# A change to a kernel

A Trainium2 kernel in Tile for eight cores. Each change is traced through the code before it is run; then its result is given, and at the end why.

## The inputs

From the reference program:

~~~python
D_MODEL = 2048
BATCH = 1
SEQ = 512
DEPTH = 1
MIX_WIDTH = D_MODEL
SSM_WIDTH = D_MODEL // 2
CONV_WIDTH = MIX_WIDTH - SSM_WIDTH
SSM_CH_PER_GROUP = 16
SSM_GROUPS = SSM_WIDTH // SSM_CH_PER_GROUP
SSM_STATE = 64
IN_WIDTH = SSM_WIDTH + 2 * CONV_WIDTH
CONV_K = 31
N_EXPERT_GROUPS = 4
EXPERTS_PER_GROUP = 8
N_EXPERTS = N_EXPERT_GROUPS * EXPERTS_PER_GROUP
EXPERT_TOP_K = 2
EXPERT_HIDDEN = D_MODEL // 8
PLE_DIM = 256
DEEPNORM_ALPHA = (2 * DEPTH) ** 0.25
DEEPNORM_BETA = (8 * DEPTH) ** -0.25
LN_EPS = 1e-5
LAMBDA_RE_MAX = -1e-4
DT_MIN = 1e-3
DT_MAX = 1e-1
kernel_name = 'hymba_s5_conformer_hmoe_deepnorm'
_first_inputs = setup_float32
_narrow_inputs = setup_float32
~~~

The reference program's inputs, by name, type and shape, before any split over the cores:

~~~text
x: bfloat16 [1, 512, 2048]
p: bfloat16 [1, 1, 512, 256]
w_in: bfloat16 [1, 2048, 3072]
b_in: bfloat16 [1, 3072]
lam_re: bfloat16 [1, 64, 64]
lam_im: bfloat16 [1, 64, 64]
log_dt: bfloat16 [1, 64]
ssm_b_re: bfloat16 [1, 64, 64, 16]
ssm_b_im: bfloat16 [1, 64, 64, 16]
ssm_c_re: bfloat16 [1, 64, 16, 64]
ssm_c_im: bfloat16 [1, 64, 16, 64]
ssm_d: bfloat16 [1, 1024]
w_glu: bfloat16 [1, 1024, 1024]
b_glu: bfloat16 [1, 1024]
w_dw: bfloat16 [1, 31, 1024]
b_dw: bfloat16 [1, 1024]
conv_ln_g: bfloat16 [1, 1024]
conv_ln_b: bfloat16 [1, 1024]
w_o: bfloat16 [1, 2048, 2048]
b_o: bfloat16 [1, 2048]
ln1_g: bfloat16 [1, 2048]
ln1_b: bfloat16 [1, 2048]
w_rg: bfloat16 [1, 2048, 4]
b_rg: bfloat16 [1, 4]
w_re: bfloat16 [1, 2048, 32]
b_re: bfloat16 [1, 32]
w_gate: bfloat16 [1, 32, 2048, 256]
w_up: bfloat16 [1, 32, 2048, 256]
w_down: bfloat16 [1, 32, 256, 2048]
ln2_g: bfloat16 [1, 2048]
ln2_b: bfloat16 [1, 2048]
w_p: bfloat16 [1, 256, 2048]
w_pg: bfloat16 [1, 2048, 2048]
b_pg: bfloat16 [1, 2048]
ln3_g: bfloat16 [1, 2048]
ln3_b: bfloat16 [1, 2048]
~~~

## The kernel

This version passes the check below. Parts that the changes do not touch are left out, as marked.

~~~python
import math
import concourse.bass as bass
from concourse import mybir
from concourse.kernels.custom_comms.mesh import (
    tile_mesh_allgather_device,
    tile_mesh_alltoall_device,
)
BF = mybir.dt.bfloat16
F32 = mybir.dt.float32
FR = mybir.dt.float32r
I32 = mybir.dt.int32
U16 = mybir.dt.uint16
A = mybir.AluOpType
ACT = mybir.ActivationFunctionType
X = mybir.AxisListType.X
G = [list(range(8))]
ALL = ("core_a", "core_b", "hbm")
ALPHA = 2.0 ** 0.25
EPS = 1e-5
ORD = {mybir.EngineType.PE, mybir.EngineType.DVE, mybir.EngineType.Activation, mybir.EngineType.SP}
MAGIC = 12582912.0
def sync_dep():
    return mybir.DependencyInfo(mybir.DependencyClass.Sync, mybir.DependencyReason.DATA)
# ... lines 24 to 40 left out
def kernel(tc, ins, outs):
    nc = tc.nc
    out = outs[0]
    V, S, T, P = nc.vector, nc.scalar, nc.tensor, nc.gpsimd
    with tc.sbuf_pool(name="sb", bufs=1) as sb, tc.psum_pool(name="ps", bufs=8) as psp, tc.manual_schedule(engines=ORD):
        pid = nc.partition_id()
        def bank():
            return psp.tile([128, 512], F32, name="bank", tag="bank")
        def reg(tag, kb, name):
            return sb.tile([128, int(kb * 512)], BF, name=name, tag=tag)
        def carver(tag, kb, name):
            t = reg(tag, kb, name)
            at = [0]
            def carve(shape, dtype, parts=128):
                n = 1
                for d in shape:
                    n *= d
                nb = n * (2 if dtype == BF else 4)
                lo = at[0]
                at[0] += (nb + 31) // 32 * 32
                assert at[0] <= kb * 1024, (name, at[0])
                ap = t[0:parts, lo // 2:(lo + nb) // 2]
                if dtype != BF:
                    ap = ap.bitcast(dtype)
                if len(shape) > 1:
                    ax = " ".join("abcde"[:len(shape)])
                    ap = ap.rearrange(f"p ({ax}) -> p {ax}", **{"abcde"[i]: shape[i] for i in range(len(shape))})
                return ap
            return carve
        e0, e1 = carver("GU0", 16, "e0"), carver("DN0", 8, "e1")
        xw = carver("XW", 3.25, "xw")
        m5 = carver("M5", 5, "m5")
        def cp(i, o, in_):
            if i % 2:
                S.copy(o, in_)
            else:
                V.tensor_copy(o, in_)
        x_sb = reg("C", 16, "x_sb")
        xv = x_sb[:].rearrange("p (t d) -> p t d", t=4)
        for t in range(4):
            nc.sync.dma_start(out=xv[:, t, :], in_=ins["x"][0, t * 128:(t + 1) * 128, :])
        identf = sb.tile([128, 128], F32, name="identf")
        V.memset(identf[:], 0.0)
        P.affine_select(out=identf[:], in_=identf[:], compare_op=A.not_equal, fill=1.0, base=0, pattern=[[-1, 128]], channel_multiplier=1)
        ident = sb.tile([128, 128], BF, name="ident")
        V.tensor_copy(ident[:], identf[:])
        iot = sb.tile([128, 128], F32, name="iot")
        P.iota(iot[:], pattern=[[1, 128]], base=0, channel_multiplier=0, allow_small_or_imprecise_dtypes=True)
        prW = e1([128], BF, 33)
        prL = e1([128], BF, 12)
        prB = e1([128], BF, 27)
        S.dma_start(
            out=prL[8:12, :].rearrange("j (g p) -> j g p", g=2),
            in_=ins["log_dt"].rearrange("o (j g) -> (o j) g", g=2).unsqueeze(2).to_broadcast([4, 2, 64]),
        )
        S.dma_start(out=prL[0:4, :], in_=ins["lam_re"].rearrange("o (j g) p -> (o j) (g p)", g=2))
        S.dma_start(out=prL[4:8, :], in_=ins["lam_im"].rearrange("o (j g) p -> (o j) (g p)", g=2))
        S.dma_start(out=prW[0:31, :], in_=ins["w_dw"][0])
        S.dma_start(out=prW[31:32, :], in_=ins["b_dw"][:, :])
        S.dma_start(out=prW[32:33, :], in_=ins["ssm_d"][:, :])
        bm = e1([2, 4, 16], BF)
        P.dma_start(out=bm[:, 0], in_=ins["ssm_b_re"][0].rearrange("(j g) p c -> (g p) j c", g=2))
        P.dma_start(out=bm[:, 1], in_=ins["ssm_b_im"][0].rearrange("(j g) p c -> (g p) j c", g=2))
# ... lines 104 to 116 left out
        def big(o, in_, after=None):
            i = nc.sync.dma_start(out=o, in_=in_)
            if len(inflight) >= 3:
                tc.add_manual_dep(i.ins, inflight[-3].ins.name, sync_dep())
            if after is not None:
                tc.add_manual_dep(i.ins, after.ins.name, sync_dep())
            inflight.append(i)
            return i
# ... lines 125 to 134 left out
        rvec = sb.tile([16, 1024], BF, name="rvec")
        brow = sb.tile([1, 36], BF, name="brow")
# ... lines 137 to 139 left out
        for i, n in enumerate(("b_o", "ln1_g", "ln1_b", "ln2_g", "ln2_b", "b_pg", "ln3_g", "ln3_b")):
            smalls.append((rvec[2 * i:2 * i + 2, :], ins[n].rearrange("o (h d) -> (o h) d", h=2)))
            if i == 2:
# ... lines 143 to 145 left out
                smalls.append((wr[:, :, 4:36], ins["w_re"][0].rearrange("(k p) e -> p k e", p=128)))
        def wload(dst, src, q):
            for k in range(4):
                big(dst[:, k], src[:, q * 4 + k, :])
                for _ in range(2):
                    if smalls:
                        o, n = smalls.pop(0)
                        nc.sync.dma_start(out=o, in_=n)
        wo = []
        for q in range(4):
            wq = reg(f"A{q}", 16, f"wo{q}")
            wqv = wq[:].rearrange("p (k f) -> p k f", k=4)
            if q < 2:
                wload(wqv, ins["w_o"][0].rearrange("(k p) f -> p k f", p=128), (q + 2) % 4)
            wo.append(wqv)
        wo = [wo[2], wo[3], wo[0], wo[1]]
        ones = sb.tile([128, 1], F32, name="ones")
        V.memset(ones[:], 1.0)
        oner = sb.tile([128, 1], FR, name="oner")
        V.tensor_copy(oner[:], ones[:])
        oneb = sb.tile([128, 1], BF, name="oneb")
        V.tensor_copy(oneb[:], ones[:])
        mh = sb.tile([128, 1], F32, name="mh")
        V.memset(mh[:], -0.5)
        onesr = oner[:].to_broadcast([128, 128])
        onesb = oneb[:].to_broadcast([128, 128])
        gmask = sb.tile([128, 2], F32, name="gmask")
        gi = sb.tile([128, 2], I32, name="gi")
        P.iota(gi[:], pattern=[[0, 2]], base=0, channel_multiplier=1)
        V.tensor_scalar(gi[:, 0:1], gi[:, 0:1], 4, 1, A.logical_shift_right, A.bitwise_and)
        V.tensor_copy(gmask[:, 1:2], gi[:, 0:1])
        V.tensor_scalar(gmask[:, 0:1], gmask[:, 1:2], -1.0, 1.0, A.mult, A.add)
        hp = e0([544], FR)
        V.tensor_scalar(hp[:, 0:30], identf[:, 0:30], 0.0, None, A.mult)
        bmm = e1([2, 4, 2, 16], BF)
        V.memset(bmm, 0.0)
        KT = e0([4, 128], BF)
        V.memset(KT, 0.0)
        ST_ = e0([2, 4, 130], BF)
        V.memset(ST_[:, :, :, 0:1], 0.0)
        xT = reg("GU2", 16, "xT")
        xTv = xT[:].rearrange("p (k t) -> p k t", k=16)
        def xblock(t, kh, eng):
            bb = bank()[:].bitcast(BF)
            for k in range(8):
                T.transpose(bb[:, k * 128:(k + 1) * 128], xv[:, t, (kh * 8 + k) * 128:(kh * 8 + k + 1) * 128], ident[:])
            cp(eng, xTv[:, kh * 8:kh * 8 + 8, t * 128:(t + 1) * 128], bb.rearrange("p (k t) -> p k t", k=8))
        pc = sb.tile([128, 72], F32, name="pc")
        def cols(src, n, lo):
            bb = bank()[:].bitcast(BF)
            T.transpose(bb[:, 0:n], src, ident[0:n, 0:n])
            V.tensor_copy(pc[:, lo:lo + n], bb[:, 0:n])
        def dg(lo, hi):
            for k in range(lo, hi):
                V.tensor_scalar(diag[:, k, :], identf[:], pc[:, 12 + k:13 + k], None, A.mult)
        diag = sb.tile([128, 31, 128], FR, name="diag", tag="GU3", padded_shape=[128, 32, 128])
# ... lines 202 to 204 left out
        sm = sb.tile([128, 64], F32, name="sm")
# ... lines 206 to 218 left out
        NT = 133
        ph = sb.tile([128, 4, 2, NT], F32, name="ph", tag="DN1", padded_shape=[128, 4, 2, 256])
        rr = sb.tile([128, 4, 2, NT], F32, name="rr", tag="DN2", padded_shape=[128, 4, 2, 256])
        mg = sb.tile([128, 4, 5], F32, name="mg")
# ... lines 223 to 237 left out
        tab = sb.tile([128, 4, 2, NT], F32, name="tab", tag="DN3", padded_shape=[128, 4, 2, 256])
# ... lines 239 to 241 left out
        pwr = sb.tile([128, 2, 4, 5], F32, name="pwr")
# ... lines 243 to 257 left out
        qd = sb.tile([128, 2, 4, 4], F32, name="qd")
        tq = sb.tile([128, 4, 4], F32, name="tq")
# ... lines 260 to 274 left out
        CT = e1([2, 4, 32], BF)
# ... lines 276 to 280 left out
        wk = sb.tile([128, 4096], F32, name="wk", tag="D")
        w1 = wk[:, 2048:2560].rearrange("p (d j c) -> p d j c", d=4, j=4)
        w2 = wk[:, 2560:3072].rearrange("p (d j c) -> p d j c", d=4, j=4)
        BM = e0([2, 4, 4, 32], BF)
        CL = e0([2, 4, 4, 32], BF)
        def bcd(src, ri, lo):
            return src[:, ri, :, lo:lo + 4].rearrange("p j d -> p d j").unsqueeze(3).to_broadcast([128, 4, 4, 32])
        def bcm(ri, m):
            return m[:, ri].unsqueeze(1).to_broadcast([128, 4, 4, 32])
# ... lines 290 to 298 left out
        def zcol(c):
            zb[c] = bank()
            for k in range(16):
                T.matmul(zb[c][:], lhsT=winv[:, c, k, :], rhs=xTv[:, k, :], start=(k == 0), stop=(k == 15))
# ... lines 303 to 305 left out
        hb = sb.tile([128, 3], F32, name="hb")
        V.tensor_scalar(hb[:], pc[:, 45:48], 0.5, None, A.mult)
        lnh = sb.tile([128, 16], F32, name="lnh")
# ... lines 309 to 317 left out
        BT = e0([4, 2, 128], BF)
# ... lines 319 to 339 left out
        BU = wk[:, 1024:2048].rearrange("p (r j t) -> p r j t", r=2, j=4)
# ... lines 341 to 352 left out
        R = wk[:, 2048:3072].rearrange("p (r j t) -> p r j t", r=2, j=4)
# ... lines 354 to 371 left out
        Q = wk[:, 0:1024].rearrange("p (r j t) -> p r j t", r=2, j=4)
# ... lines 373 to 393 left out
        T.matmul(ybv, lhsT=dd, rhs=uv, start=False, stop=True, skip_group_check=True)
# ... lines 395 to 399 left out
        pairm = sb.tile([128, 128], F32, name="pairm")
# ... lines 401 to 403 left out
        pdiff = sb.tile([128, 128], F32, name="pdiff")
        V.tensor_scalar(pdiff[:], identf[:], 2.0, None, A.mult)
        V.tensor_sub(pdiff[:], pdiff[:], pairm[:])
        tval = sb.tile([128, 8], F32, name="tval")
        P.iota(tval[0:64, :], pattern=[[0, 8]], base=-63, channel_multiplier=1, allow_small_or_imprecise_dtypes=True)
        P.iota(tval[64:128, :], pattern=[[64, 8]], base=-448, channel_multiplier=0, allow_small_or_imprecise_dtypes=True)
        ltri = sb.tile([64, 2, 64], BF, name="ltri")
        V.memset(ltri[:], 1.0)
        P.affine_select(out=ltri[:], in_=ltri[:], compare_op=A.is_gt, fill=0.0, base=0, pattern=[[0, 2], [1, 64]], channel_multiplier=-1)
        bb = bank()[:].bitcast(BF)
        for k in range(2):
            T.transpose(bb[:, k * 64:(k + 1) * 64], pown[:, k * 128:(k + 1) * 128], ident[0:64, 0:64])
        pT = sb.tile([128, 2, 64], BF, name="pT")
        V.tensor_copy(pT[:].rearrange("p k t -> p (k t)"), bb[:, 0:128])
        for q in range(2):
            for k in range(4):
                big(wo[q][:, k], ins["w_o"][0].rearrange("(k p) f -> p k f", p=128)[:, 4 * q + k, :], after=gelu if q == k == 0 else None)
                for _ in range(2):
                    if smalls:
                        o, n = smalls.pop(0)
                        nc.sync.dma_start(out=o, in_=n)
        gu, dn = [], []
        for e in range(4):
            g_ = reg(f"GU{e}", 16, f"gu{e}")
            gv = g_[:].rearrange("p (k f) -> p k f", k=16)
            for q in range(2):
                ks = slice(q * 8, q * 8 + 8)
                i = big(gv[:, ks, 0:256], ins["w_gate"][0, e].rearrange("(k p) f -> p k f", p=128)[:, ks])
                if (e, q) == (2, 0):
                    held = i
                big(gv[:, ks, 256:512], ins["w_up"][0, e].rearrange("(k p) f -> p k f", p=128)[:, ks])
            d_ = reg(f"DN{e}", 8, f"dn{e}")
            dv = d_[:].rearrange("p (k f) -> p k f", k=2)
            for q in range(2):
                big(dv[:, q], ins["w_down"][0, e].rearrange("(k p) f -> p k f", p=128)[:, q])
            gu.append(gv)
            dn.append(dv)
        def rsqrt(o, v, tmp):
            V.tensor_scalar(o.bitcast(I32), v.bitcast(I32), -0.5, 1597463007.0, A.mult, A.add)
            V.tensor_scalar(v, v, -0.5, None, A.mult)
            for _ in range(3):
                V.tensor_mul(tmp, o, o)
                V.tensor_mul(tmp, tmp, v)
                V.scalar_tensor_tensor(o, tmp, 1.5, o, A.add, A.mult)
        cf = s3([8, 64], FR)
        V.tensor_copy(cf[:], cvr[:])
        b4 = bank()
        for k in range(8):
            T.matmul(b4[:, 0:64], lhsT=onesr, rhs=cf[:, k, :], start=(k == 0), stop=(k == 7))
        mu = s3([64], F32)
        V.tensor_scalar(mu[:], b4[:, 0:64], 1.0 / 1024, None, A.mult)
        xc = s3([8, 64], F32)
        V.tensor_sub(xc[:], cvr[:], mu[:].unsqueeze(1).to_broadcast([128, 8, 64]))
        sq = s3([8, 64], FR)
        S.activation(sq[:], xc[:], ACT.Square)
        zr = s3([8, 64], BF)
        S.copy(zr, zf)
        b5 = bank()
        b5v = b5[:].rearrange("p (m t) -> p m t", m=8)
        def glu(lo, hi):
            for m in range(lo, hi):
                for k in range(8):
                    T.matmul(b5v[:, m, :], lhsT=wgluv[:, k, m * 128:(m + 1) * 128], rhs=zr[:, k, :], start=(k == 0), stop=(k == 7))
        glu(0, 4)
        b6 = bank()
        for k in range(8):
            T.matmul(b6[0:64, 0:2], lhsT=sq[:, k, :], rhs=oner[:].to_broadcast([128, 2]), start=(k == 0), stop=(k == 7))
        vv = s3([2], F32)
        V.tensor_scalar(vv[0:64, 0:1], b6[0:64, 0:1], 1.0 / 1024, EPS, A.mult, A.add)
        P.tensor_tensor(vv[0:64, 1:2], vv[0:64, 0:1], mh[0:64], A.pow)
        V.tensor_mul(xc, xc, lnh[:, 0:8].unsqueeze(2).to_broadcast([128, 8, 64]))
        T.matmul(b4[:, 64:128], lhsT=vv[0:64, 1:2].to_broadcast([64, 128]), rhs=identf[0:64, 0:64], start=True, stop=True)
        glu(4, 8)
        th = s3([8, 64], F32)
        mix = m5([24, 64], BF)
        for q in range(2):
            g4 = slice(4 * q, 4 * q + 4)
            V.tensor_mul(xc[:, g4], xc[:, g4], b4[:, 64:128].unsqueeze(1).to_broadcast([128, 4, 64]))
            V.tensor_add(xc[:, g4], xc[:, g4], lnh[:, 8 + 4 * q:12 + 4 * q].unsqueeze(2).to_broadcast([128, 4, 64]))
            S.activation(th[:, g4], xc[:, g4], ACT.Tanh)
        for q in range(2):
            g4 = slice(4 * q, 4 * q + 4)
            V.scalar_tensor_tensor(xc[:, g4], th[:, g4], 1.0, xc[:, g4], A.add, A.mult)
            S.copy(mix[:, 8 + 4 * q:12 + 4 * q], xc[:, g4])
            V.tensor_sub(mix[:, 16 + 4 * q:20 + 4 * q], xc[:, g4], mix[:, 8 + 4 * q:12 + 4 * q])
        gx = s3([8, 64], F32)
        V.tensor_scalar(zf, zf, 0.5, None, A.mult)
        V.tensor_add(gx, b5v, pc[:, 64:72].unsqueeze(2).to_broadcast([128, 8, 64]))
        S.activation(gx, gx, ACT.Tanh, scale=0.5)
        V.scalar_tensor_tensor(mix[:, 0:8, :], gx, 1.0, zf, A.add, A.mult)
        def vec(i, last=True):
            r = []
            for c in range(2):
                b = bank()
                for h in range(2):
                    T.matmul(b[h * 64:h * 64 + 64, :], lhsT=ident[0:16, 2 * i + h:2 * i + h + 1].to_broadcast([16, 64]), rhs=rvec[:, c * 512:(c + 1) * 512], start=True, stop=last, tile_position=(0, h * 64), skip_group_check=True)
                r.append(b)
            return r
        st = sb.tile([128, 16], F32, name="st")
        bns = sb.tile([128, 2, 6], F32, name="bns")
        def stats(r, c):
            V.bn_stats(bns[:, c, :], r[:, c * 512:(c + 1) * 512])
        def layernorm(r, gb_, bb_, o, done):
            V.bn_aggr(st[:, 0:2], bns[:].rearrange("p c s -> p (c s)"))
            b = bank()
            T.matmul(b[:, 0:2], lhsT=pairm[:], rhs=st[:, 0:2], start=True, stop=True)
            T.matmul(b[:, 2:3], lhsT=pdiff[:], rhs=st[:, 0:1], start=True, stop=True)
            V.tensor_scalar(st[:, 2:5], b[:, 0:3], 0.5, None, A.mult)
            V.scalar_tensor_tensor(st[:, 5:6], st[:, 4:5], st[:, 4:5], st[:, 3:4], A.mult, A.add)
            V.tensor_scalar(st[:, 6:7], st[:, 5:6], EPS, None, A.add)
            P.tensor_tensor(st[:, 7:8], st[:, 6:7], mh[:], A.pow)
            for c in range(2):
                q = slice(c * 512, (c + 1) * 512)
                V.scalar_tensor_tensor(r[:, q], r[:, q], st[:, 2:3], gb_[c][:], A.subtract, A.mult)
            for c in range(2):
                q = slice(c * 512, (c + 1) * 512)
                V.scalar_tensor_tensor(o(c), r[:, q], st[:, 7:8], bb_[c][:], A.mult, A.add)
                done(c)
        yo = vec(0, False)
        for c, seq in ((0, range(8, 24)), (0, range(8)), (1, range(8, 24)), (1, range(8))):
            for i in seq:
                kb = i if i < 16 else i - 8
                for h in range(2):
                    T.matmul(yo[c][h * 64:h * 64 + 64, :], lhsT=mix[:, i, :], rhs=wo[kb // 4][:, kb % 4, h * 1024 + c * 512:h * 1024 + c * 512 + 512], start=False, stop=(i == 7), tile_position=(0, h * 64), skip_group_check=True)
        l1 = carver("A0", 16, "l1")
        r1 = l1([1024], F32)
        for c in range(2):
            V.scalar_tensor_tensor(r1[:, c * 512:(c + 1) * 512], xown[:, c * 512:(c + 1) * 512], ALPHA, yo[c][:], A.mult, A.add)
# ... lines 532 to 536 left out
        hrecv = sb.tile([128, 2, 2, 8, 256], BF, name="hrecv", tag="C")
        htb = [None, None]
        def hcast(c):
            q = slice(c * 512, (c + 1) * 512)
            S.copy(hhi[:, q], hf[:, q])
            htb[c] = bank()[:].bitcast(BF)
            for k in range(4):
                T.transpose(htb[c][:, k * 128:(k + 1) * 128], hhi[:, c * 512 + k * 128:c * 512 + (k + 1) * 128], ident[:])
# ... lines 545 to 564 left out
        lg = sb.tile([128, 36], F32, name="lg")
        V.tensor_copy(lg[:], lb[:, 0:36])
        rt = sb.tile([128, 24], F32, name="rt")
# ... lines 568 to 570 left out
        em = sb.tile([128, 4, 8], F32, name="em")
        V.scalar_tensor_tensor(em[:], rt[:, 7:11].unsqueeze(2).to_broadcast([128, 4, 8]), 1e30, lg[:, 4:36].rearrange("p (g e) -> p g e", g=4), A.mult, A.add)
        S.activation(rt[:, 2:6], lg[:, 0:4], ACT.Exp, bias=rt[:, 1:2], scale=1.0, accum_out=rt[:, 6:7])
        emf = em[:].rearrange("p g e -> p (g e)")
        V.max(rt[:, 12:20], emf)
        V.tensor_scalar(rt[:, 11:12], rt[:, 12:13], -1.0, None, A.mult)
        S.activation(rt[:, 20:21], rt[:, 13:14], ACT.Exp, bias=rt[:, 11:12], scale=1.0)
        ex = sb.tile([128, 32], F32, name="ex")
        S.activation(ex[:], emf, ACT.Exp, bias=rt[:, 11:12], scale=1.0)
        V.scalar_tensor_tensor(rt[:, 20:21], rt[:, 20:21], 1.0, rt[:, 6:7], A.add, A.mult)
        V.reciprocal(rt[:, 21:22], rt[:, 20:21])
        V.tensor_scalar(emf, emf, rt[:, 13:14], rt[:, 21:22], A.is_ge, A.mult)
        cw = sb.tile([128, 8, 4], F32, name="cw")
        V.tensor_mul(cw[:].rearrange("p s e -> p (s e)"), ex[:], emf)
        cwr = sb.tile([128, 8, 4], F32, name="cwr")
        tile_mesh_alltoall_device(tc, cwr[:], cw[:], replica_groups=G, stream="x4")
        V.tensor_scalar(hf, hf, ALPHA, None, A.mult)
        mk = sb.tile([128, 8, 4], BF, name="mk")
        mki = V.tensor_scalar(mk[:], cwr[:], 0.0, None, A.is_gt)
        tc.add_manual_dep(held.ins, mki.ins.name, sync_dep())
        pb = bank()
        pbv = pb[:, 0:32].rearrange("p (s e) -> p s e", s=8)
        for s in range(7):
            T.matmul(pbv[:, s + 1:8, :], lhsT=oneb[0:64, :].to_broadcast([64, 128]), rhs=mk[0:64, s, :].unsqueeze(1).to_broadcast([64, 7 - s, 4]), start=(s == 0), stop=False, skip_group_check=True)
        T.matmul(pb[:, 0:32], lhsT=ltri[:].rearrange("k d t -> k (d t)"), rhs=mk[0:64].rearrange("p s e -> p (s e)"), start=False, stop=True, skip_group_check=True)
        pos = sb.tile([128, 8, 4], F32, name="pos")
        V.tensor_scalar(pos[:], mk[:], -4096.0, 4096.0, A.mult, A.add)
        V.tensor_add(pos[:], pos[:], pbv)
        rt3 = carver("D", 16, "rt3")
        pi = rt3([32], I32)
        plf, phf = rt3([32], I32), rt3([32], I32)
        A16, B8 = rt3([8, 4, 16], BF), rt3([8, 4, 8], BF)
        iotb = rt3([128], BF)
        V.tensor_copy(iotb, iot[:])
        SW, SWT = rt3([8, 2, 128], BF), rt3([16, 128], BF)
        rep16 = rt3([128], F32, 16)
        V.tensor_copy(rep16.rearrange("p (r q) -> p r q", q=16), identf[0:16, 0:16].unsqueeze(1).to_broadcast([16, 8, 16]))
        V.tensor_copy(pi, pos[:].rearrange("p s e -> p (s e)"))
        V.tensor_scalar(plf, pi, 15, None, A.bitwise_and)
        V.tensor_scalar(phf, pi, 4, None, A.logical_shift_right)
        V.tensor_tensor(A16.rearrange("p s e q -> p (s e) q"), iot[:, 0:16].unsqueeze(1).to_broadcast([128, 32, 16]), plf.unsqueeze(2).to_broadcast([128, 32, 16]), A.is_equal)
        b8v = B8.rearrange("p s e q -> p (s e) q")
        V.tensor_tensor(b8v, iot[:, 0:8].unsqueeze(1).to_broadcast([128, 32, 8]), phf.unsqueeze(2).to_broadcast([128, 32, 8]), A.is_equal)
        V.tensor_mul(b8v.rearrange("p (s e) q -> p s (e q)", s=8), b8v.rearrange("p (s e) q -> p s (e q)", s=8), tval[:].unsqueeze(2).to_broadcast([128, 8, 32]))
        ib = bank()
        for e in range(4):
            for s in range(8):
                T.matmul(ib[0:16, e * 8:e * 8 + 8], lhsT=A16[:, s, e, :], rhs=B8[:, s, e, :], start=(s == 0), stop=(s == 7))
        ixf = sb.tile([16, 32], F32, name="ixf")
        V.tensor_scalar(ixf[:], ib[0:16, 0:32], 511.0, 2.0, A.add, A.mult)
        T.matmul(ib[:, 64:96], lhsT=rep16, rhs=ixf[:], start=True, stop=True)
        idx = sb.tile([128, 4, 8], U16, name="idx")
        V.tensor_copy(idx[:].rearrange("p e q -> p (e q)"), ib[:, 64:96])
        hsel = reg("A3", 16, "hsel")
        hsv = hsel[:].rearrange("p (e c h s k) -> p e c h s k", e=4, c=2, h=2, k=4)
        for e in range(4):
            for c in range(2):
                for h in range(2):
                    P.indirect_copy(
                        out=hsv[:, e, c, h].rearrange("p s k -> p (s k)").bitcast(F32).rearrange("p (s k) -> p s k", k=2),
                        data=hrecv[:, c, h].rearrange("p r f -> p (r f)").bitcast(F32).rearrange("p (t k) -> p t k", k=2),
                        idxs=idx[:, e, :], i_know_this_is_slow=True)
        posh = sb.tile([128, 8, 2], F32, name="posh")
        cwh = sb.tile([128, 8, 2], F32, name="cwh")
        for h in range(2):
            V.tensor_copy(posh[h * 64:h * 64 + 64], pos[h * 64:h * 64 + 64, :, 2 * h:2 * h + 2])
            V.tensor_copy(cwh[h * 64:h * 64 + 64], cwr[h * 64:h * 64 + 64, :, 2 * h:2 * h + 2])
        for s in range(8):
            for e in range(2):
                V.tensor_scalar(SW[:, s, e, :], iotb, posh[:, s, e:e + 1], cwh[:, s, e:e + 1], A.is_equal, A.mult)
        xw2 = carver("XW", 3.25, "xw2")
        at = xw2([256], F32)
        ab2, aT2 = [xw2([256], BF) for _ in range(2)], [xw2([2, 128], BF) for _ in range(2)]
        gbs = {}
        def gateup(e):
            gbs[e] = bank()
            n = 0
            for c in range(2):
                for h in range(2):
                    for k in range(4):
                        T.matmul(gbs[e][:], lhsT=hsv[:, e, c, h, :, k], rhs=gu[e][:, h * 8 + c * 4 + k, :], start=(n == 0), stop=(n == 15))
                        n += 1
        def act(e):
            gb = gbs[e]
            S.activation(at, gb[:, 0:256], ACT.Tanh, scale=0.5)
            V.scalar_tensor_tensor(at, at, 1.0, gb[:, 0:256], A.add, A.mult)
            V.scalar_tensor_tensor(ab2[e % 2], at, 0.5, gb[:, 256:512], A.mult, A.mult)
        def atrans(e):
            bb = bank()[:].bitcast(BF)
            for k in range(2):
                T.transpose(bb[:, k * 128:(k + 1) * 128], ab2[e % 2][:, k * 128:(k + 1) * 128], ident[:])
            V.tensor_copy(aT2[e % 2].rearrange("p k t -> p (k t)"), bb[:, 0:256])
        def down(e):
            for c in range(4):
                db = bank()
                for k in range(2):
                    T.matmul(db[:], lhsT=aT2[e % 2][:, k, :], rhs=dn[e][:, k, c * 512:(c + 1) * 512], start=(k == 0), stop=(k == 1))
                cp(c, yev[:, e, c * 512:(c + 1) * 512], db[:])
        def swt(q):
            bb = bank()[:].bitcast(BF)
            for k in range(8):
                T.transpose(bb[:, k * 128:(k + 1) * 128], SW.rearrange("p s e f -> p (s e) f")[:, q * 8 + k, :], ident[:])
            S.copy(SWT[:, q * 8:q * 8 + 8, :].rearrange("p k t -> p (k t)"), bb)
        gateup(0)
        ye = reg("GU0", 16, "ye")
        yev = ye[:].rearrange("p (e d) -> p e d", e=4)
        swt(0)
        swt(1)
        act(0)
        for e in range(4):
            if e < 3:
                gateup(e + 1)
            atrans(e)
            if e < 3:
                act(e + 1)
            down(e)
        send = sb.tile([128, 4, 8, 256], BF, name="send", tag="GU2")
        erecv = sb.tile([128, 4, 8, 256], BF, name="erecv", tag="GU1")
        def scatter(c):
            for s2 in range(4):
                b = bank()
                for sp in range(2):
                    s = s2 * 2 + sp
                    for e in range(4):
                        for h in range(2):
                            T.matmul(b[h * 64:h * 64 + 64, sp * 256:sp * 256 + 256], lhsT=SWT[:, s * 2 + e % 2, (e // 2) * 64:(e // 2) * 64 + 64], rhs=yev[:, e, h * 1024 + c * 256:h * 1024 + c * 256 + 256], start=(e == 0), stop=(e == 3), tile_position=(0, h * 64), skip_group_check=True)
                cp(s2, send[:, c, s2 * 2:s2 * 2 + 2, :].rearrange("p s f -> p (s f)"), b[:])
            tile_mesh_alltoall_device(tc, erecv[:, c], send[:, c], replica_groups=G, stream="x5" + str(c))
        wg = []
        for q in range(4):
            wq = reg(f"A{q}", 16, f"wpg{q}")
            wqv = wq[:].rearrange("p (k f) -> p k f", k=4)
            for k in range(4):
                big(wqv[:, k], ins["w_pg"][0].rearrange("(k p) f -> p k f", p=128)[:, q * 4 + k, :])
            wg.append(wqv)
        wp = reg("DN0", 8, "wp")
        wpv = wp[:].rearrange("p (k f) -> p k f", k=2)
        for k in range(2):
            big(wpv[:, k], ins["w_p"][0].rearrange("(k p) f -> p k f", p=128)[:, k])
        l2, l3 = carver("GU3", 16, "l2"), carver("DN3", 8, "l3")
        r1, scr, h2, h2b, sg = l2([1024], F32), l2([1024], BF), l2([1024], F32), l2([1024], BF), l2([1024], F32)
        pw, ob, h2T = l3([1024], F32), l3([1024], BF), l3([8, 128], BF)
        scatter(0)
        scatter(1)
        scatter(2)
        for c in range(2):
            b = bank()
            for k in range(2):
                for h in range(2):
                    T.matmul(b[h * 64:h * 64 + 64, :], lhsT=pT[:, k, :], rhs=wpv[:, k, h * 1024 + c * 512:h * 1024 + c * 512 + 512], start=(k == 0), stop=(k == 1), tile_position=(0, h * 64), skip_group_check=True)
            V.tensor_scalar(pw[:, c * 512:(c + 1) * 512], b[:], 0.5, None, A.mult)
        scatter(3)
        def combine(c):
            b = bank()
            for q in range(2):
                for s in range(8):
                    T.matmul(b[:, q * 256:q * 256 + 256], lhsT=ident[:], rhs=erecv[:, 2 * c + q, s, :], start=(s == 0), stop=(s == 7))
            V.tensor_add(r1[:, c * 512:(c + 1) * 512], b[:], hf[:, c * 512:(c + 1) * 512])
            stats(r1, c)
        combine(0)
        gb_, bb_ = vec(3), vec(4)
        combine(1)
        htb = [None, None]
        def h2cast(c):
            q = slice(c * 512, (c + 1) * 512)
            S.copy(h2b[:, q], h2[:, q])
            htb[c] = bank()[:].bitcast(BF)
            for k in range(4):
                T.transpose(htb[c][:, k * 128:(k + 1) * 128], h2b[:, c * 512 + k * 128:c * 512 + (k + 1) * 128], ident[:])
        layernorm(r1, gb_, bb_, lambda c: h2[:, c * 512:(c + 1) * 512], h2cast)
        for c in range(2):
            cp(c, h2T[:, c * 4:c * 4 + 4, :].rearrange("p k t -> p (k t)"), htb[c][:, 0:512])
        gb2 = vec(5, False)
        for c in range(2):
            for k in range(8):
                for hk in range(2):
                    i = hk * 8 + k
                    for h in range(2):
                        T.matmul(gb2[c][h * 64:h * 64 + 64, :], lhsT=h2T[:, k, hk * 64:hk * 64 + 64], rhs=wg[i // 4][:, i % 4, h * 1024 + c * 512:h * 1024 + c * 512 + 512], start=False, stop=(k == 7 and hk == 1), tile_position=(0, h * 64), skip_group_check=True)
            cs_ = slice(c * 512, (c + 1) * 512)
            S.activation(sg[:, cs_], gb2[c][:], ACT.Tanh, scale=0.5)
            V.scalar_tensor_tensor(sg[:, cs_], sg[:, cs_], 1.0, pw[:, cs_], A.add, A.mult)
            V.scalar_tensor_tensor(r1[:, cs_], h2[:, cs_], ALPHA, sg[:, cs_], A.mult, A.add)
            stats(r1, c)
        orecv = sb.tile([128, 2, 8, 512], BF, name="orecv", tag="GU2")
        obv = ob.rearrange("p (c f) -> p c f", c=2)
        def give(c):
            tile_mesh_allgather_device(tc, orecv[:, c], obv[:, c], "R p f -> S p R f", replica_groups=G, stream=str(c) + "x6")
            for h in range(2):
                nc.sync.dma_start(
                    out=out[0].rearrange("(s t) (h c d) -> t h c s d", s=8, h=2, c=2)[:, h, c], in_=orecv[h * 64:h * 64 + 64, c])
        layernorm(r1, vec(6), vec(7), lambda c: obv[:, c], give)
~~~

## The check

Each version is built for the chip and then run in the instruction-level simulator with its race detector on. The run must end, and the outputs must be finite and agree with the reference within bounds. A version can fail by a data race, a semaphore race, a deadlock, NaN or inf, wrong values, a read of memory that it has not written, or a refusal by the build. The simulator fills memory that was never written with NaN and refuses most reads of bytes that still belong to an earlier tile. Tile gives a tile its slot at its first write; tiles of one tag take their slots in the order in which the code first writes them, while other ready work may be reordered; a deadlock over slots is found when the kernel is built.

## Change 1, to the kernel above

~~~diff
--- before.py
+++ after.py
@@ -75,6 +75,10 @@
                 S.copy(o, in_)
             else:
                 V.tensor_copy(o, in_)
+        def warm(n):
+            b = bank()
+            for _ in range(n):
+                T.matmul(b[:], lhsT=ident[:], rhs=ident[:].unsqueeze(1).to_broadcast([128, 4, 128]), start=True, stop=True)
         x_sb = reg("C", 16, "x_sb")
         xv = x_sb[:].rearrange("p (t d) -> p t d", t=4)
         for t in range(4):
@@ -165,6 +169,8 @@
         V.tensor_copy(oner[:], ones[:])
         oneb = sb.tile([128, 1], BF, name="oneb")
         V.tensor_copy(oneb[:], ones[:])
+        zero = sb.tile([128, 1], F32, name="zero")
+        V.memset(zero[:], 0.0)
         mh = sb.tile([128, 1], F32, name="mh")
         V.memset(mh[:], -0.5)
         onesr = oner[:].to_broadcast([128, 128])
@@ -422,22 +428,21 @@
                     if smalls:
                         o, n = smalls.pop(0)
                         nc.sync.dma_start(out=o, in_=n)
-        gu, dn = [], []
-        for e in range(4):
-            g_ = reg(f"GU{e}", 16, f"gu{e}")
-            gv = g_[:].rearrange("p (k f) -> p k f", k=16)
+        gu, dn, held = [], [], []
+        def expert_weights(e):
             for q in range(2):
                 ks = slice(q * 8, q * 8 + 8)
-                i = big(gv[:, ks, 0:256], ins["w_gate"][0, e].rearrange("(k p) f -> p k f", p=128)[:, ks])
+                i = big(gu[e][:, ks, 0:256], ins["w_gate"][0, e].rearrange("(k p) f -> p k f", p=128)[:, ks])
                 if (e, q) == (2, 0):
-                    held = i
-                big(gv[:, ks, 256:512], ins["w_up"][0, e].rearrange("(k p) f -> p k f", p=128)[:, ks])
-            d_ = reg(f"DN{e}", 8, f"dn{e}")
-            dv = d_[:].rearrange("p (k f) -> p k f", k=2)
+                    held.append(i)
+                big(gu[e][:, ks, 256:512], ins["w_up"][0, e].rearrange("(k p) f -> p k f", p=128)[:, ks])
             for q in range(2):
-                big(dv[:, q], ins["w_down"][0, e].rearrange("(k p) f -> p k f", p=128)[:, q])
-            gu.append(gv)
-            dn.append(dv)
+                big(dn[e][:, q], ins["w_down"][0, e].rearrange("(k p) f -> p k f", p=128)[:, q])
+        for e in range(4):
+            gu.append(reg(f"GU{e}", 16, f"gu{e}")[:].rearrange("p (k f) -> p k f", k=16))
+            dn.append(reg(f"DN{e}", 8, f"dn{e}")[:].rearrange("p (k f) -> p k f", k=2))
+            if e < 3:
+                expert_weights(e)
         def rsqrt(o, v, tmp):
             V.tensor_scalar(o.bitcast(I32), v.bitcast(I32), -0.5, 1597463007.0, A.mult, A.add)
             V.tensor_scalar(v, v, -0.5, None, A.mult)
@@ -464,10 +469,12 @@
             for m in range(lo, hi):
                 for k in range(8):
                     T.matmul(b5v[:, m, :], lhsT=wgluv[:, k, m * 128:(m + 1) * 128], rhs=zr[:, k, :], start=(k == 0), stop=(k == 7))
+        warm(5)
         glu(0, 4)
         b6 = bank()
         for k in range(8):
             T.matmul(b6[0:64, 0:2], lhsT=sq[:, k, :], rhs=oner[:].to_broadcast([128, 2]), start=(k == 0), stop=(k == 7))
+        warm(4)
         vv = s3([2], F32)
         V.tensor_scalar(vv[0:64, 0:1], b6[0:64, 0:1], 1.0 / 1024, EPS, A.mult, A.add)
         P.tensor_tensor(vv[0:64, 1:2], vv[0:64, 0:1], mh[0:64], A.pow)
@@ -503,11 +510,13 @@
         bns = sb.tile([128, 2, 6], F32, name="bns")
         def stats(r, c):
             V.bn_stats(bns[:, c, :], r[:, c * 512:(c + 1) * 512])
-        def layernorm(r, gb_, bb_, o, done):
+        def layernorm(r, gb_, bb_, o, done, busy=0):
             V.bn_aggr(st[:, 0:2], bns[:].rearrange("p c s -> p (c s)"))
             b = bank()
             T.matmul(b[:, 0:2], lhsT=pairm[:], rhs=st[:, 0:2], start=True, stop=True)
             T.matmul(b[:, 2:3], lhsT=pdiff[:], rhs=st[:, 0:1], start=True, stop=True)
+            if busy:
+                warm(busy)
             V.tensor_scalar(st[:, 2:5], b[:, 0:3], 0.5, None, A.mult)
             V.scalar_tensor_tensor(st[:, 5:6], st[:, 4:5], st[:, 4:5], st[:, 3:4], A.mult, A.add)
             V.tensor_scalar(st[:, 6:7], st[:, 5:6], EPS, None, A.add)
@@ -587,12 +596,23 @@
         V.tensor_scalar(hf, hf, ALPHA, None, A.mult)
         mk = sb.tile([128, 8, 4], BF, name="mk")
         mki = V.tensor_scalar(mk[:], cwr[:], 0.0, None, A.is_gt)
-        tc.add_manual_dep(held.ins, mki.ins.name, sync_dep())
+        tc.add_manual_dep(held[0].ins, mki.ins.name, sync_dep())
         pb = bank()
         pbv = pb[:, 0:32].rearrange("p (s e) -> p s e", s=8)
         for s in range(7):
             T.matmul(pbv[:, s + 1:8, :], lhsT=oneb[0:64, :].to_broadcast([64, 128]), rhs=mk[0:64, s, :].unsqueeze(1).to_broadcast([64, 7 - s, 4]), start=(s == 0), stop=False, skip_group_check=True)
         T.matmul(pb[:, 0:32], lhsT=ltri[:].rearrange("k d t -> k (d t)"), rhs=mk[0:64].rearrange("p s e -> p (s e)"), start=False, stop=True, skip_group_check=True)
+        kb_ = bank()
+        for s in range(8):
+            T.matmul(kb_[0:1, 0:4], lhsT=oneb[0:64, :], rhs=mk[0:64, s, :], start=(s == 0), stop=(s == 7))
+        cnt = sb.tile([1, 8], I32, name="cnt")
+        cnf = sm[0:1, 48:56]
+        S.copy(cnf[:, 0:4], kb_[0:1, 0:4])
+        send = sb.tile([128, 4, 8, 256], BF, name="send", tag="A1")
+        S.copy(send[:].rearrange("p c s f -> p (c s f)"), zero[:].to_broadcast([128, 8192]))
+        P.tensor_scalar(cnf[:, 4:5], cnf[:, 0:1], cnf[:, 1:2], cnf[:, 2:3], A.max, A.max)
+        P.tensor_scalar(cnf[:, 4:5], cnf[:, 4:5], cnf[:, 3:4], None, A.max)
+        P.tensor_copy(cnt[:, 0:5], cnf[:, 0:5])
         pos = sb.tile([128, 8, 4], F32, name="pos")
         V.tensor_scalar(pos[:], mk[:], -4096.0, 4096.0, A.mult, A.add)
         V.tensor_add(pos[:], pos[:], pbv)
@@ -623,35 +643,27 @@
         V.tensor_copy(idx[:].rearrange("p e q -> p (e q)"), ib[:, 64:96])
         hsel = reg("A3", 16, "hsel")
         hsv = hsel[:].rearrange("p (e c h s k) -> p e c h s k", e=4, c=2, h=2, k=4)
-        for e in range(4):
+        def gather(dst, ix):
             for c in range(2):
                 for h in range(2):
                     P.indirect_copy(
-                        out=hsv[:, e, c, h].rearrange("p s k -> p (s k)").bitcast(F32).rearrange("p (s k) -> p s k", k=2),
+                        out=dst[:, c, h].rearrange("p s k -> p (s k)").bitcast(F32).rearrange("p (s k) -> p s k", k=2),
                         data=hrecv[:, c, h].rearrange("p r f -> p (r f)").bitcast(F32).rearrange("p (t k) -> p t k", k=2),
-                        idxs=idx[:, e, :], i_know_this_is_slow=True)
+                        idxs=ix, i_know_this_is_slow=True)
         posh = sb.tile([128, 8, 2], F32, name="posh")
         cwh = sb.tile([128, 8, 2], F32, name="cwh")
         for h in range(2):
             V.tensor_copy(posh[h * 64:h * 64 + 64], pos[h * 64:h * 64 + 64, :, 2 * h:2 * h + 2])
             V.tensor_copy(cwh[h * 64:h * 64 + 64], cwr[h * 64:h * 64 + 64, :, 2 * h:2 * h + 2])
-        for s in range(8):
-            for e in range(2):
-                V.tensor_scalar(SW[:, s, e, :], iotb, posh[:, s, e:e + 1], cwh[:, s, e:e + 1], A.is_equal, A.mult)
         xw2 = carver("XW", 3.25, "xw2")
         at = xw2([256], F32)
         ab2, aT2 = [xw2([256], BF) for _ in range(2)], [xw2([2, 128], BF) for _ in range(2)]
         gbs = {}
-        def gateup(e):
-            gbs[e] = bank()
-            n = 0
-            for c in range(2):
-                for h in range(2):
-                    for k in range(4):
-                        T.matmul(gbs[e][:], lhsT=hsv[:, e, c, h, :, k], rhs=gu[e][:, h * 8 + c * 4 + k, :], start=(n == 0), stop=(n == 15))
-                        n += 1
-        def act(e):
-            gb = gbs[e]
+        def gumm(b, hh, w, lo=0, hi=4):
+            for n in range(4 * lo, 4 * hi):
+                c, h, k = n // 8, n // 4 % 2, n % 4
+                T.matmul(b[:], lhsT=hh[:, c, h, :, k], rhs=w[:, h * 8 + c * 4 + k, :], start=(n == 0), stop=(n == 15))
+        def act(gb, e):
             S.activation(at, gb[:, 0:256], ACT.Tanh, scale=0.5)
             V.scalar_tensor_tensor(at, at, 1.0, gb[:, 0:256], A.add, A.mult)
             V.scalar_tensor_tensor(ab2[e % 2], at, 0.5, gb[:, 256:512], A.mult, A.mult)
@@ -660,6 +672,75 @@
             for k in range(2):
                 T.transpose(bb[:, k * 128:(k + 1) * 128], ab2[e % 2][:, k * 128:(k + 1) * 128], ident[:])
             V.tensor_copy(aT2[e % 2].rearrange("p k t -> p (k t)"), bb[:, 0:256])
+        SWf = SW.rearrange("p s e f -> p (s e f)")
+        SW1 = SWf[:, 0:1024].rearrange("p (s f) -> p s f", s=8)
+        SW1T = SWf[:, 1024:2048].rearrange("p (s f) -> p s f", s=8)
+        hx = reg("A2", 16, "hx")[:, 0:2048].rearrange("p (c h s k) -> p c h s k", c=2, h=2, k=4)
+        idx2 = rt3([8], I32)[:, 0:4].bitcast(U16)
+        yo2 = rt3([2048], BF)
+        A16x, B8x = rt3([8, 16], BF), rt3([8, 8], BF)
+        phx, posx, cwx = rt3([8], I32), rt3([8], F32), rt3([8], F32)
+        def overflow():
+            V.tensor_scalar(phx, phx, -8, None, A.add)
+            V.tensor_scalar(posx, posx, -128.0, None, A.add)
+            V.tensor_tensor(B8x, iot[:, 0:8].unsqueeze(1).to_broadcast([128, 8, 8]), phx.unsqueeze(2).to_broadcast([128, 8, 8]), A.is_equal)
+            V.tensor_mul(B8x, B8x, tval[:].unsqueeze(2).to_broadcast([128, 8, 8]))
+            xb = bank()
+            for s in range(8):
+                T.matmul(xb[0:16, 0:8], lhsT=A16x[:, s, :], rhs=B8x[:, s, :], start=(s == 0), stop=(s == 7))
+            V.tensor_scalar(ixf[:, 0:8], xb[0:16, 0:8], 511.0, 2.0, A.add, A.mult)
+            T.matmul(xb[:, 64:72], lhsT=rep16, rhs=ixf[:, 0:8], start=True, stop=True)
+            V.tensor_copy(idx2, xb[:, 64:72])
+            gather(hx, idx2)
+            V.tensor_tensor(SW1, iotb.unsqueeze(1).to_broadcast([128, 8, 128]), posx.unsqueeze(2).to_broadcast([128, 8, 128]), A.is_equal)
+            V.tensor_tensor(SW1, SW1, cwx.unsqueeze(2).to_broadcast([128, 8, 128]), A.mult)
+            bb = bank()[:].bitcast(BF)
+            for s in range(8):
+                T.transpose(bb[:, s * 128:(s + 1) * 128], SW1[:, s, :], ident[:])
+            V.tensor_copy(SW1T.rearrange("p s f -> p (s f)"), bb)
+            gbx = bank()
+            gumm(gbx, hx, gu[3])
+            act(gbx, 0)
+            atrans(0)
+            for c in range(4):
+                db = bank()
+                for k in range(2):
+                    T.matmul(db[:], lhsT=aT2[0][:, k, :], rhs=dn[3][:, k, c * 512:(c + 1) * 512], start=(k == 0), stop=(k == 1))
+                S.copy(yo2[:, c * 512:(c + 1) * 512], db[:])
+            for s in range(8):
+                for c in range(2):
+                    b = bank()
+                    for h in range(2):
+                        T.matmul(b[h * 64:h * 64 + 64, :], lhsT=SW1T[:, s, 0:64], rhs=yo2[:, h * 1024 + c * 512:h * 1024 + c * 512 + 512], start=True, stop=True, tile_position=(0, h * 64), skip_group_check=True)
+                    sv = send[:, 2 * c:2 * c + 2, s, :]
+                    V.tensor_add(sv, sv, b[:].rearrange("p (q f) -> p q f", q=2))
+        most = nc.values_load(cnt[0:1, 4:5], min_val=0, max_val=512)
+        with tc.If(most > 128):
+            more = rt3([4], I32, 1)
+            V.tensor_scalar(more, cnt[:, 0:4], -1, None, A.add)
+            V.tensor_scalar(more, more, 7, None, A.arith_shift_right)
+            with tc.For_i(0, 4, 1) as e:
+                rounds = nc.values_load(more[0:1, bass.ds(e, 1)], min_val=-1, max_val=3)
+                with tc.If(rounds > 0):
+                    nc.sync.dma_start(out=gu[3][:, :, 0:256], in_=ins["w_gate"][0][bass.ds(e, 1)].rearrange("o (k p) f -> p (o k) f", p=128))
+                    nc.sync.dma_start(out=gu[3][:, :, 256:512], in_=ins["w_up"][0][bass.ds(e, 1)].rearrange("o (k p) f -> p (o k) f", p=128))
+                    nc.sync.dma_start(out=dn[3], in_=ins["w_down"][0][bass.ds(e, 1)].rearrange("o (k p) f -> p (o k) f", p=128))
+                    V.tensor_copy(A16x, A16[:, :, bass.ds(e, 1), :].rearrange("p s o q -> p s (o q)"))
+                    V.tensor_copy(phx, phf.rearrange("p (s e) -> p s e", s=8)[:, :, bass.ds(e, 1)].rearrange("p s o -> p (s o)"))
+                    V.tensor_copy(posx, pos[:, :, bass.ds(e, 1)].rearrange("p s o -> p (s o)"))
+                    V.tensor_copy(cwx, cwr[:, :, bass.ds(e, 1)].rearrange("p s o -> p (s o)"))
+                    with tc.For_i(0, rounds, 1):
+                        overflow()
+        for e in range(4):
+            gather(hsv[:, e], idx[:, e, :])
+        for s in range(8):
+            for e in range(2):
+                V.tensor_scalar(SW[:, s, e, :], iotb, posh[:, s, e:e + 1], cwh[:, s, e:e + 1], A.is_equal, A.mult)
+        expert_weights(3)
+        def gateup(e, lo=0, hi=4):
+            if lo == 0:
+                gbs[e] = bank()
+            gumm(gbs[e], hsv[:, e], gu[e], lo, hi)
         def down(e):
             for c in range(4):
                 db = bank()
@@ -671,20 +752,28 @@
             for k in range(8):
                 T.transpose(bb[:, k * 128:(k + 1) * 128], SW.rearrange("p s e f -> p (s e) f")[:, q * 8 + k, :], ident[:])
             S.copy(SWT[:, q * 8:q * 8 + 8, :].rearrange("p k t -> p (k t)"), bb)
-        gateup(0)
         ye = reg("GU0", 16, "ye")
         yev = ye[:].rearrange("p (e d) -> p e d", e=4)
+        warm(8)
+        gateup(0, 0, 2)
         swt(0)
         swt(1)
-        act(0)
+        gateup(0, 2, 4)
+        act(gbs[0], 0)
         for e in range(4):
             if e < 3:
-                gateup(e + 1)
+                gateup(e + 1, 0, 2)
             atrans(e)
-            if e < 3:
-                act(e + 1)
-            down(e)
-        send = sb.tile([128, 4, 8, 256], BF, name="send", tag="GU2")
+            if e < 2:
+                gateup(e + 1, 2, 3)
+                down(e)
+                gateup(e + 1, 3, 4)
+                act(gbs[e + 1], e + 1)
+            else:
+                if e == 2:
+                    gateup(3, 2, 4)
+                    act(gbs[3], 3)
+                down(e)
         erecv = sb.tile([128, 4, 8, 256], BF, name="erecv", tag="GU1")
         def scatter(c):
             for s2 in range(4):
@@ -694,11 +783,12 @@
                     for e in range(4):
                         for h in range(2):
                             T.matmul(b[h * 64:h * 64 + 64, sp * 256:sp * 256 + 256], lhsT=SWT[:, s * 2 + e % 2, (e // 2) * 64:(e // 2) * 64 + 64], rhs=yev[:, e, h * 1024 + c * 256:h * 1024 + c * 256 + 256], start=(e == 0), stop=(e == 3), tile_position=(0, h * 64), skip_group_check=True)
-                cp(s2, send[:, c, s2 * 2:s2 * 2 + 2, :].rearrange("p s f -> p (s f)"), b[:])
+                sv = send[:, c, s2 * 2:s2 * 2 + 2, :].rearrange("p s f -> p (s f)")
+                V.tensor_add(sv, sv, b[:])
             tile_mesh_alltoall_device(tc, erecv[:, c], send[:, c], replica_groups=G, stream="x5" + str(c))
         wg = []
         for q in range(4):
-            wq = reg(f"A{q}", 16, f"wpg{q}")
+            wq = reg(("A0", "A2", "GU2", "A3")[q], 16, f"wpg{q}")
             wqv = wq[:].rearrange("p (k f) -> p k f", k=4)
             for k in range(4):
                 big(wqv[:, k], ins["w_pg"][0].rearrange("(k p) f -> p k f", p=128)[:, q * 4 + k, :])
@@ -713,13 +803,14 @@
         scatter(0)
         scatter(1)
         scatter(2)
+        scatter(3)
+        gb_, bb_ = vec(3), vec(4)
         for c in range(2):
             b = bank()
             for k in range(2):
                 for h in range(2):
                     T.matmul(b[h * 64:h * 64 + 64, :], lhsT=pT[:, k, :], rhs=wpv[:, k, h * 1024 + c * 512:h * 1024 + c * 512 + 512], start=(k == 0), stop=(k == 1), tile_position=(0, h * 64), skip_group_check=True)
             V.tensor_scalar(pw[:, c * 512:(c + 1) * 512], b[:], 0.5, None, A.mult)
-        scatter(3)
         def combine(c):
             b = bank()
             for q in range(2):
@@ -728,7 +819,6 @@
             V.tensor_add(r1[:, c * 512:(c + 1) * 512], b[:], hf[:, c * 512:(c + 1) * 512])
             stats(r1, c)
         combine(0)
-        gb_, bb_ = vec(3), vec(4)
         combine(1)
         htb = [None, None]
         def h2cast(c):
@@ -737,7 +827,8 @@
             htb[c] = bank()[:].bitcast(BF)
             for k in range(4):
                 T.transpose(htb[c][:, k * 128:(k + 1) * 128], h2b[:, c * 512 + k * 128:c * 512 + (k + 1) * 128], ident[:])
-        layernorm(r1, gb_, bb_, lambda c: h2[:, c * 512:(c + 1) * 512], h2cast)
+        warm(4)
+        layernorm(r1, gb_, bb_, lambda c: h2[:, c * 512:(c + 1) * 512], h2cast, 12)
         for c in range(2):
             cp(c, h2T[:, c * 4:c * 4 + 4, :].rearrange("p k t -> p (k t)"), htb[c][:, 0:512])
         gb2 = vec(5, False)
@@ -752,7 +843,7 @@
             V.scalar_tensor_tensor(sg[:, cs_], sg[:, cs_], 1.0, pw[:, cs_], A.add, A.mult)
             V.scalar_tensor_tensor(r1[:, cs_], h2[:, cs_], ALPHA, sg[:, cs_], A.mult, A.add)
             stats(r1, c)
-        orecv = sb.tile([128, 2, 8, 512], BF, name="orecv", tag="GU2")
+        orecv = sb.tile([128, 2, 8, 512], BF, name="orecv", tag="GU1")
         obv = ob.rearrange("p (c f) -> p c f", c=2)
         def give(c):
             tile_mesh_allgather_device(tc, orecv[:, c], obv[:, c], "R p f -> S p R f", replica_groups=G, stream=str(c) + "x6")
~~~

### Trace

1. The hunks, in order.
   - `warm(n)`: n matmuls into one fresh bank, never read.
   - `zero`: a [128,1] F32 tile, memset to 0.
   - Expert loads become `expert_weights(e)`. Only e=0..2 are issued here, and `held` becomes a list.
   - `warm(5)` and `warm(4)` around `glu(0,4)`; `layernorm` gains `busy`.
   - `kb_` counts, `cnt`, `cnf = sm[0:1,48:56]`. `send` moves to tag A1 and is zero-filled.
   - `gather`, `gumm` and `act(gb,e)` are refactors; the SW build moves later.
   - Overflow path: `hx` on A2, new carves from `rt3`, `tc.If`, two `tc.For_i`. `expert_weights(3)` follows it.
   - `gateup` is split in parts, `scatter` adds into `send`, and the `wpg` tags become A0, A2, GU2, A3.
   - The `pw`, `vec(3)`, `vec(4)` and `scatter(3)` order changes; `orecv` moves to GU1.

2. Does `rt3` overflow its 16 KiB? Old carves: `pi` 128, `plf` and `phf` 256, A16 1024, B8 512, `iotb` 256, SW 4096, SWT 4096, `rep16` 512, giving 10880. New carves: `idx2` 32, `yo2` 4096, A16x 256, B8x 128, three of 32, `more` padded to 32. The total is 15520 of 16384, so the assert holds.

3. Who fills `send` before its first read? `scatter` now does `V.tensor_add(sv, sv, b[:])`. The fill `S.copy(send[:]..., zero[:].to_broadcast([128, 8192]))` covers 4*8*256 = 8192 elements, all of it, unconditionally. `zero` is memset long before. The A1 predecessor is a `wo` quarter, last read by the `yo` matmuls, which stand before. No later tile takes A1. One operand of the add is in PSUM and one in SBUF, which is legal.

4. Count path. `kb_[0:1,0:4]` sums `mk[0:64,s,:]` over s=0..7, with start at s=0 and stop at s=7: one group in its own bank. ScalarE moves it to SBUF, since GpSimd cannot touch PSUM as the Trainium skill states. Pool reads `cnf` columns 0..3 and writes 4; `tensor_copy` reads 0:5, all written. The chained Pool operations all lie on partition 0, and the tile dependencies order them. `most` is at most 8*64 = 512, equal to `max_val`.

5. Rounds. `more = (cnt-1)>>7`: 0 gives -1, 128 gives 0, 129 gives 1, 512 gives 3. That is inside [-1, 3]. Add and shift are separate instructions, so no arithmetic/bitwise mixing occurs.

6. Overflow arithmetic. In round 1 `phx` drops by 8 and `posx` by 128, so rank 128 becomes 0. Unselected tokens start at 4096 or more; after three rounds they are still above 3700, so neither compare hits. A16x needs no change because 128 is a multiple of 16. In SW1T, columns 0:64 are the tokens. Output half h takes `yo2` at `h*1024+c*512`; split by q this is chunk 2c+q, matching `scatter`'s `h*1024+c*256`. The main path handles ranks below 128 only, so nothing is counted twice.

7. Are the loop's operands written first? `phx`, `posx`, `cwx`, A16x and `gu[3]`/`dn[3]` are written in the outer body before `overflow()`. `hx` is written whole by four gathers: c, h each 2, 128*4 elements, 2048 in all. `ixf` and `rep16` were written earlier. The SW area is rewritten afterwards in full (16 blocks of 128), before `swt`. If the branch is skipped, none of the overflow temporaries is read later.

8. Dynamic slices. Does `"p s o -> p (s o)"` with o=1 and s stride 4 merge? The unit dimension adds no step, so the result is one dim of count 8, step 4; whether the builder drops it first is not visible. For `"o (k p) f -> p (o k) f"` the strides are contiguous (o stride is 16 k-strides for the gate, 2 for down).

9. First writes of `gu[3]`, `dn[3]` and `hx` inside a conditional loop: could slots hang? Their predecessors are `diag`, `tab` and a `wo` quarter, whose printed readers finish earlier. `expert_weights(3)` rewrites the same gu/dn tiles whole after the branch, so both paths give defined bytes. Its `inflight[-3]` dependencies name DMAs issued before the branch, which do not wait on anything later. The default back edge is a drain and barrier, so a next trip's DMA cannot overtake PE reads of `gu[3]`.

10. Is `held[0]` there when used? `expert_weights(2)` runs in the loop before, so the list has one entry. SP stops at that DMA until `mk`, and `mk` needs no later SP load; the wo loads precede it.

11. Expert pipeline. Trip e=0: `gateup(1,0,2)`, `atrans(0)`, `gateup(1,2,3)`, `down(0)`, `gateup(1,3,4)`, `act(1)`. n runs 0..7, 8..11, 12..15: start once and stop once, with other banks between. e=1 is alike. e=2: `gateup(3,0,2)`, `atrans(2)`, `gateup(3,2,4)`, `act(3)`, `down(2)`. e=3: `atrans(3)`, `down(3)`. `ab2[1]` written by `act(3)` was last read by `atrans(1)`. `ye` takes GU0 at `down(0)`, after every `gateup(0)` part.

12. Tag sequences. GU1: `win`, `gu[1]`, `erecv`, `orecv`; combine's reads of `erecv` end before `give`. GU2: xT, `gu[2]`, `wpg2`; `gateup(2)` does not need the wpg load. A2: wo, `hx`, `wpg1`. A3: wo, `hsel`, `wpg3`, freed by `gateup(3)`. On SP, `wp` is behind these. The `pw` matmuls wait for `wp`, and none of those releases needs a matmul after `pw`: gateups and `scatter` come earlier on PE. No cycle.

13. PSUM count. In the first norm: b4, b5, b6, two warms and two `yo` banks make 7. In the second: four vec banks, the layernorm bank, a warm, then two `htb`, at most 8; the warm bank frees without a reader, after its matmuls. `warm` reads `ident`, written at the start. Moving `vec(3)` and `vec(4)` before `pw` leaves four banks for rolling use.

14. Collectives: stream names and shapes are unchanged, and every core reaches each call outside the branch, so divergent branches only delay peers. The helper internals are not printed.

15. Forecast: no fault follows from the printed lines. The riskiest new access is the read-modify-write of `send` in `scatter` and `overflow`, closed by the full `S.copy` zero fill. Residual risk is the builder's treatment of slots and manual dependencies around the conditional loops, and the unit-dimension rearranges. It should pass.

Verdict before the run: it passes the check (chance of passing: 70 in 100).

### Result

The version passed the check.

## Why change 1 passed

A near version was refused by the build:

~~~text
AssertionError: tensor_scalar on nc.gpsimd: op0=arith_shift_right and op1=bypass must each be one of bypass, add, subtract, mult, max, min, is_equal, is_gt, is_ge, is_le, is_lt, the Pool engine's TENSOR_SCALAR op set (neuron-cc: NCC_IXCG966 "Instruction engine check failed (Pool)"; a bit-vector op pair is a Vector-engine-only form there, NCC_IBIR766). not_equal and the bit-vector ops run on nc.vector.tensor_scalar; divide, pow, mod and abs_max on neither engine's tensor_scalar
~~~

From that version to this one (the hunks that bear on the fault; 9 others are left out):

~~~diff
--- before.py
+++ after.py
@@ -603,11 +607,11 @@
             T.matmul(kb_[0:1, 0:4], lhsT=oneb[0:64, :], rhs=mk[0:64, s, :], start=(s == 0), stop=(s == 7))
         cnt = sb.tile([1, 8], I32, name="cnt")
-        S.copy(cnt[:, 0:4], kb_[0:1, 0:4])
+        cnf = sm[0:1, 48:56]
+        S.copy(cnf[:, 0:4], kb_[0:1, 0:4])
         send = sb.tile([128, 4, 8, 256], BF, name="send", tag="A1")
         S.copy(send[:].rearrange("p c s f -> p (c s f)"), zero[:].to_broadcast([128, 8192]))
-        P.tensor_scalar(cnt[:, 0:4], cnt[:, 0:4], -1, None, A.add)
-        P.tensor_scalar(cnt[:, 0:4], cnt[:, 0:4], 7, None, A.arith_shift_right)
-        P.tensor_tensor(cnt[:, 4:6], cnt[:, 0:2], cnt[:, 2:4], A.max)
-        P.tensor_tensor(cnt[:, 4:5], cnt[:, 4:5], cnt[:, 5:6], A.max)
+        P.tensor_scalar(cnf[:, 4:5], cnf[:, 0:1], cnf[:, 1:2], cnf[:, 2:3], A.max, A.max)
+        P.tensor_scalar(cnf[:, 4:5], cnf[:, 4:5], cnf[:, 3:4], None, A.max)
+        P.tensor_copy(cnt[:, 0:5], cnf[:, 0:5])
         pos = sb.tile([128, 8, 4], F32, name="pos")
         V.tensor_scalar(pos[:], mk[:], -4096.0, 4096.0, A.mult, A.add)
@@ -711,8 +715,11 @@
                     sv = send[:, 2 * c:2 * c + 2, s, :]
                     V.tensor_add(sv, sv, b[:].rearrange("p (q f) -> p q f", q=2))
-        most = nc.values_load(cnt[0:1, 4:5], min_val=-1, max_val=3)
-        with tc.If(most > 0):
+        most = nc.values_load(cnt[0:1, 4:5], min_val=0, max_val=512)
+        with tc.If(most > 128):
+            more = rt3([4], I32, 1)
+            V.tensor_scalar(more, cnt[:, 0:4], -1, None, A.add)
+            V.tensor_scalar(more, more, 7, None, A.arith_shift_right)
             with tc.For_i(0, 4, 1) as e:
-                rounds = nc.values_load(cnt[0:1, bass.ds(e, 1)], min_val=-1, max_val=3)
+                rounds = nc.values_load(more[0:1, bass.ds(e, 1)], min_val=-1, max_val=3)
                 with tc.If(rounds > 0):
                     nc.sync.dma_start(out=gu[3][:, :, 0:256], in_=ins["w_gate"][0][bass.ds(e, 1)].rearrange("o (k p) f -> p (o k) f", p=128))
~~~

The count arithmetic for the overflow test could most easily have broken, because it runs on two engines with different op sets. The near version did it all on Pool. The message names `tensor_scalar on nc.gpsimd: op0=arith_shift_right and op1=bypass`, which is the line `P.tensor_scalar(cnt[:, 0:4], cnt[:, 0:4], 7, None, A.arith_shift_right)`. The deciding rule comes from that message: Pool's `tensor_scalar` takes bypass, add, subtract, mult, the max/min and the listed compare ops, and bit-vector ops run on `nc.vector.tensor_scalar`.

This version leaves Pool only `A.max` with `A.max`, a single `A.max`, and a `tensor_copy` from `cnf` to `cnt`. The shift is now `V.tensor_scalar(more, more, 7, None, A.arith_shift_right)`, after a separate add. The branch still means the same: `most > 128` on the raw count replaces `most > 0` on shifted rounds, and `more` gives 0, 1 and 3 rounds for counts 128, 129 and 512.

The zero fill of `send`, the conditional rewrite of `gu[3]` and the split `gateup` groups also hold by the printed lines. Whether the overflow arm was entered in the check is not shown.

On a chip. No chip run of this version is shown, and a pass in the simulator leaves that open.

The trace in hindsight. The forecast was right. Steps 3, 6, 7 and 11 carry it; step 5 checks the shift's values but never its engine, which is where the near version was refused.
Step 9, "`inflight[-3]` dependencies name DMAs issued before the branch", is false: of the six loads of `expert_weights(3)` the last three name that call's own first three, issued after it. They still form no cycle.
Step 13, "a warm", is false: `warm(4)` and the 12 in `layernorm` take two banks, so 4+1+2+2 is 9 tiles over 8 slots; both `gb_` banks and the layernorm's are read before the first `htb` is written, so fewer are held at once.
The result settles step 8's doubt about unit-dimension rearranges and step 9's about slots in the branch, as far as the build goes. Steps 9, 12 and 14 rest partly on left-out lines.

To carry over. When integer arithmetic is placed on Pool, check each op of `tensor_scalar` against the op set in the builder's message; here the shift had to go to the Vector engine, and, because the maximum is now taken over raw counts, the branch threshold changed with it.
